# A change to a kernel

A Trainium2 kernel in raw Bass. Each change is traced through the code before it is run; then its result is given, and at the end why.

## The inputs

From the reference program:

~~~python
D_MODEL = 1024
BATCH = 1
SEQ = 512
DEPTH = 2
GRID_W = 64
WIN_ROWS = 8
WIN_COLS = 16
NA_HEADS = 16
NA_HEAD_DIM = D_MODEL // NA_HEADS
DIFF_HEADS = 8
DIFF_HEAD_DIM = D_MODEL // (2 * DIFF_HEADS)
Q_BLOCK = 128
N_BUCKETS = 32
MAX_DISTANCE = 128
N_GROUPS = 4
EXPERTS_PER_GROUP = 4
N_EXPERTS = N_GROUPS * EXPERTS_PER_GROUP
TOP_K_INNER = 2
D_EXPERT = 512
MOE_BLOCK = 256
N_MIXERS = 2
N_NA_LAYERS = (DEPTH + 1) // 2
N_DIFF_LAYERS = DEPTH // 2
RMS_EPS = 1e-6
kernel_name = 'hybrid_natten_diffattn_hmoe_encoder'
_drawn_inputs = setup_inputs
def setup_inputs(seed: int = 0) -> dict:
    key = jax.random.key(seed)
    ks = jax.random.split(key, 26)
    f32 = jnp.float32
    D = D_MODEL
    def nrm(k, shape, scale):
        return jax.random.normal(k, shape, f32) * scale
    return {
        'x': nrm(ks[0], (BATCH, SEQ, D), 1.0),
        'mix_norm_g': 1.0 + nrm(ks[1], (DEPTH, D), 0.02),
        'ffn_norm_g': 1.0 + nrm(ks[2], (DEPTH, D), 0.02),
        'na_w_qkv': nrm(ks[3], (N_NA_LAYERS, D, 3 * D), D ** -0.5),
        'na_w_o': nrm(ks[4], (N_NA_LAYERS, D, D), D ** -0.5),
        'na_q_g': 1.0 + nrm(ks[5], (N_NA_LAYERS, NA_HEAD_DIM), 0.02),
        'na_k_g': 1.0 + nrm(ks[6], (N_NA_LAYERS, NA_HEAD_DIM), 0.02),
        'na_rpb': nrm(ks[7], (N_NA_LAYERS, NA_HEADS, 2 * WIN_ROWS - 1, 2 * WIN_COLS - 1), 0.1),
        'diff_w_qkv': nrm(ks[8], (N_DIFF_LAYERS, D, 3 * D), D ** -0.5),
        'diff_w_o': nrm(ks[9], (N_DIFF_LAYERS, D, D), D ** -0.5),
        'diff_q_g': 1.0 + nrm(ks[10], (N_DIFF_LAYERS, DIFF_HEAD_DIM), 0.02),
        'diff_k_g': 1.0 + nrm(ks[11], (N_DIFF_LAYERS, DIFF_HEAD_DIM), 0.02),
        'diff_lq1': nrm(ks[12], (N_DIFF_LAYERS, DIFF_HEAD_DIM), 0.1),
        'diff_lk1': nrm(ks[13], (N_DIFF_LAYERS, DIFF_HEAD_DIM), 0.1),
        'diff_lq2': nrm(ks[14], (N_DIFF_LAYERS, DIFF_HEAD_DIM), 0.1),
        'diff_lk2': nrm(ks[15], (N_DIFF_LAYERS, DIFF_HEAD_DIM), 0.1),
        'diff_subln_g': 1.0 + nrm(ks[16], (N_DIFF_LAYERS, 2 * DIFF_HEAD_DIM), 0.02),
        'rel_bias': nrm(ks[17], (N_BUCKETS, DIFF_HEADS), 0.1),
        'router_group_w': nrm(ks[18], (DEPTH, D, N_GROUPS), D ** -0.5),
        'router_group_b': nrm(ks[19], (DEPTH, N_GROUPS), 0.01),
        'router_expert_w': nrm(ks[20], (DEPTH, D, N_EXPERTS), D ** -0.5),
        'router_expert_b': nrm(ks[21], (DEPTH, N_EXPERTS), 0.01),
        'moe_w_gate': nrm(ks[22], (DEPTH, N_EXPERTS, D, D_EXPERT), D ** -0.5),
        'moe_w_up': nrm(ks[23], (DEPTH, N_EXPERTS, D, D_EXPERT), D ** -0.5),
        'moe_w_down': nrm(ks[24], (DEPTH, N_EXPERTS, D_EXPERT, D), D_EXPERT ** -0.5),
    }
def setup_inputs(seed=0):
    import zlib
    import numpy as np
    out = dict(_drawn_inputs(seed))
    spreads = {}
    factors = {'na_k_g': 2.792,
     'diff_k_g': 2.886,
     'diff_lq2': 5.484,
     'diff_subln_g': 2.852,
     'router_group_b': 2.847}
    for name, (base, spread) in spreads.items():
        noise = np.random.default_rng([zlib.crc32(name.encode()), seed]).standard_normal(out[name].shape)
        drawn = base * np.exp(spread * noise) if base else spread * noise
        out[name] = __import__('jax').numpy.asarray(drawn.astype(out[name].dtype))
    for name, factor in factors.items():
        out[name] = (out[name] * factor).astype(out[name].dtype)
    return out
~~~

## The kernel

This version passes the check below. Parts that the changes do not touch are left out, as marked.

~~~python
import math
from collections import namedtuple
from contextlib import ExitStack, contextmanager
import numpy as np
import concourse.bass as bass
from concourse import mybir
ALU = mybir.AluOpType
ACT = mybir.ActivationFunctionType
F32 = mybir.dt.float32
F32R = mybir.dt.float32r
I32 = mybir.dt.int32
AX_X = mybir.AxisListType.X
P = 128
D = 1024
SEQ = 512
TT = SEQ // P
KD = D // P
CH = 512
GRID_W = 64
ROWS = SEQ // GRID_W
WIN_ROWS, WIN_COLS = 8, 16
# ... lines 22 to 24 left out
DIFF_HEADS = 8
N_BUCKETS, MAX_DISTANCE = 32, 128
# ... lines 27 to 32 left out
N_PARAM = 16
# ... lines 34 to 63 left out
def constants():
# ... lines 65 to 77 left out
    for n, (q0, k0) in enumerate([(0, 0), (GRID_W - TILE_COLS, GRID_W - 2 * TILE_COLS)]):
# ... lines 79 to 81 left out
        seen = (k[None, :] >= start[:, None]) & (k[None, :] < start[:, None] + WIN_COLS)
        part("mask")[:, 256 * n:256 * (n + 1)] = np.where(seen, 0, FAR)[::-1]
# ... lines 84 to 87 left out
class Seen:
    def __init__(self):
        self.n, self.extra = {}, {}
    def now(self, name):
        n = self.n.get(name, 0)
        return n + self.extra[name] if name in self.extra else n
    def next(self, name):
        n = self.now(name)
# ... lines 96 to 98 left out
    def turns(self, i, times, per):
        start = dict(self.n)
        self.extra = {k: i * v for k, v in per.items()}
        yield
        self.extra = {}
        for k in set(start) | set(self.n) | set(per):
            had = self.n.get(k, 0) - start.get(k, 0)
            assert had == per.get(k, 0), (k, had, per.get(k, 0))
            self.n[k] = start.get(k, 0) + per.get(k, 0) * times
Further = namedtuple("Further", "slots hits rows rows_read xg xT_full xT w w_used up silu hid hT_full hT "
                     "y_full y y_written y_got step one")
def build(nc, x_in, mix_g, ffn_g, na_qkv, na_o, na_qg, na_kg, na_rpb, df_qkv, df_o, df_qg, df_kg,
          lq1, lk1, lq2, lk2, subln_g, rel_bias, rg_w, rg_b, re_w, re_b, w_gate, w_up, w_down,
          const_in, bucket_in, out):
    with ExitStack() as ctx:
        def sb(name, shape, dt=F32):
            return ctx.enter_context(nc.sbuf_tensor(name, shape, dt))
# ... lines 116 to 125 left out
        def sem(name):
            return ctx.enter_context(nc.semaphore(name))
# ... lines 128 to 130 left out
        dist_bias = scratch("dist_bias", [DIFF_HEADS, 2 * SEQ])
# ... lines 132 to 135 left out
        wring = sb_with_twin("wring", [P, 3, KD * CH])
        qkv = sb_with_twin("qkv", [P, TT, 3 * D])
        hT = sb_with_twin("hT", [P, KD, SEQ])
# ... lines 139 to 147 left out
        wr = sb("wr", [P, KD, 20])
# ... lines 149 to 195 left out
        ident, before, ones, iota, mask = (view(n) for n in ("ident", "before", "ones", "iota", "mask"))
# ... lines 197 to 207 left out
        sq = work[:, 0:1024].rearrange("p (u n) -> p u n", u=2)
        xg = work[:, 0:1024]
        xT = work[:, 1024:2048].rearrange("p (k n) -> p k n", k=KD)
        xT_low = qkT[:].rearrange("p a n -> p (a n)").rearrange("p (k n) -> p k n", k=KD)
# ... lines 212 to 216 left out
        flat = qkv[:].rearrange("p t n -> p (t n)")
        y_got = flat[:, 0:8 * D].rearrange("p (t a n) -> p t a n", t=TT, a=2)
        w_up_hi = flat[:, 0:2 * KD * CH].rearrange("p (s n) -> p s n", s=2)
        w_over = flat[:, 0:3 * KD * CH].rearrange("p (s n) -> p s n", s=3)
        table = qkv[0:NG, :, D:D + 4 * TAB_R]
        flat_bias = bias[:].rearrange("p a n -> p (a n)")
        bkt = flat_bias[0:N_BUCKETS, 0:2 * SEQ]
        rpb_sb = flat_bias[0:NG, 1024:1024 + 465].rearrange("p (r c) -> p r c", r=2 * WIN_ROWS - 1)
        relb = flat_bias[0:N_BUCKETS, 1504:1504 + DIFF_HEADS]
        lvec = flat_bias[:, 1520:1520 + 4 * HD].rearrange("p (a n) -> p a n", a=4)
        lprod = o_sb[:, 0:2, 0:HD]
        dist_sb = qkT[0:DIFF_HEADS].rearrange("p a n -> p (a n)")
        psum = ctx.enter_context(nc.psum_tensor("psum", [P, 8, CH], F32))
        def bank(b, w=CH):
            return psum[:, b, 0:w]
        const_loaded, param_loaded = sem("const_loaded"), sem("param_loaded")
        x_loaded = [sem(f"x_loaded_{t}") for t in range(TT)]
        x_in_order, gain_loaded, router_loaded = sem("x_in_order"), sem("gain_loaded"), sem("router_loaded")
        squared, rstd_ready, h_ready = sem("squared"), sem("rstd_ready"), sem("h_ready")
        lam_sums, lam_exps, gains_scaled = sem("lam_sums"), sem("lam_exps"), sem("gains_scaled")
# ... lines 237 to 242 stand in the diff
        chunk_done = [sem(f"chunk_done_{s}") for s in range(3)]
        bank_full = [sem(f"bank_full_{b}") for b in range(8)]
        bank_read = [sem(f"bank_read_{b}") for b in range(8)]
        sq_ready, sq_read, norms_ready = sem("sq_ready"), sem("sq_read"), sem("norms_ready")
        qkv_ready = sem("qkv_ready")
        stage_ready = sem("stage_ready")
        q_full, k_full, oT_full = sem("q_full"), sem("k_full"), sem("oT_full")
        qT_ready, kT_ready, oT_ready = sem("qT_ready"), sem("kT_ready"), sem("oT_ready")
        scores_full, scores_taken = sem("scores_full"), sem("scores_taken")
        pT_full = [sem(f"pT_full_{n}") for n in range(2)]
        pT_taken = [sem(f"pT_taken_{n}") for n in range(2)]
        v_full, v_taken = sem("v_full"), sem("v_taken")
        v_staged, probs_ready = sem("v_staged"), sem("probs_ready")
        bias_loaded = [sem(f"bias_loaded_{n}") for n in range(4)]
        bias_masked, max_ready = sem("bias_masked"), sem("max_ready")
# ... lines 258 to 273 left out
        def qkv_use(layer, s, i):
            return per_layer[s] * layer + 1 + i
# ... lines 276 to 285 left out
        def w_cols(s):
            return wring[:, s, :].rearrange("p (k n) -> p k n", k=KD)
        w_hi = work[:, 1024:5120].rearrange("p (b n) -> p b n", b=2)
        h_tiles = h[:].rearrange("p t (k n) -> p t k n", k=KD)
        def half_chunk(s, b):
            return wring[:, s, b * 2048:(b + 1) * 2048]
        def chunk_of(layer, c):
            return (c % 3, qkv_use(layer, c % 3, c // 3)) if c < 6 else (c - 6, out_use(layer, c - 6))
        def w_rows(s):
            return wring[:, s, :].rearrange("p (k n) -> p k n", k=KF)
        qkv_w, out_w = [na_qkv[0], df_qkv[0]], [na_o[0], df_o[0]]
# ... lines 297 to 301 left out
        def _(sp):
            def load(s, use, src, k):
                if not (isinstance(use, int) and use == 1):
                    sp.wait_ge(chunk_done[s], use - 1)
                for b in range(2):
                    dst = wring[:, s, b * 2048:(b + 1) * 2048].rearrange("p (k n) -> p k n", k=k // 2)
                    sp.dma_start(dst, src[:, b * (k // 2):(b + 1) * (k // 2), :]).then_inc(w_loaded[s][b], 16)
            def cols(w, c):
                return w.rearrange("(k p) n -> p k n", p=P)[:, :, c * CH:(c + 1) * CH]
# ... lines 311 to 313 left out
                for n in range(2):
                    head = 2 * j + n
                    if head >= 4:
                        sp.wait_ge(max_ready, head - 3)
                    for masked, a, w, first in ((0, 0, 256, 0), (1, 256, 384, -TILE_COLS), (0, 640, 256, -TILE_COLS)):
                        at = (masked * NG + head) * ROWS * TAB_R + (first + COFF_PAD) * ROWS
                        sp.dma_start(na_bias[head % 4][:, a:a + w],
                                     bass.AP(rpb_table.tensor, at, [[ROWS, TILE_COLS], [TAB_R, ROWS], [1, w]])
                                     ).then_inc(bias_loaded[head % 4], 16)
            def bias_head(j):
                n = j % 2
                sp.wait_ge(max_ready, NG if j < 2 else NG + TT * (j - 1))
                sp.dma_start(bias[:, n, :], bass.AP(dist_bias.tensor, j * 2 * SEQ, [[1, P], [1, BIAS_W]])
                             ).then_inc(bias_loaded[n], 16)
            perm = x_in[0].rearrange("(r c) d -> c r d", c=GRID_W)
# ... lines 329 to 334 stand in the diff
                for b in range(2):
                    sp.dma_start(gcol[b * HD:(b + 1) * HD, n:n + 1],
                                 g[0].rearrange("(d o) -> d o", o=1)).then_inc(param_loaded, 16)
            sp.dma_start(gcol[:, 4:5], subln_g[0].rearrange("(d o) -> d o", o=1)).then_inc(param_loaded, 16)
            for n, v in enumerate((lq1, lk1, lq2, lk2)):
                sp.dma_start(lvec[:, n, :], v.to_broadcast([P, HD])).then_inc(param_loaded, 16)
            sp.dma_start(rpb_sb, na_rpb[0]).then_inc(param_loaded, 16)
            for layer in range(2):
                for i in range(2):
# ... lines 344 to 350 stand in the diff
                if layer == 0:
                    sp.wait_ge(table_written, 48)
                    bias_pair(0)
                for s in range(2):
                    load(s, out_use(layer, s), cols(out_w[layer], s), KD)
                if layer == 0:
                    sp.wait_ge(chunk_done[2], qkv_use(0, 2, 1))
                    for j in range(1, PAIRS):
                        bias_pair(j)
                else:
                    for j in range(DIFF_HEADS):
                        bias_head(j)
                def load_up(e):
                    load(0, expert_use(layer, 0, e), expert(w_gate[layer], e), KD)
                    load(1, expert_use(layer, 1, e), expert(w_up[layer], e), KD)
                def load_down(e):
                    load(2, expert_use(layer, 2, e), expert(w_down[layer], e), KF)
# ... lines 368 to 370 left out
                with sp.Fori(0, NE - 2) as i:
# ... lines 372 to 374 left out
                with sp.If(fullest(sp, layer) > P):
                    with sp.Fori(0, NE) as e:
                        sp.wait_ge(mo[layer].w_used, e + 1)
                        for n, (w, k) in enumerate(((w_gate, KD), (w_up, KD), (w_down, KF))):
# ... lines 379 to 385 left out
        def _(pool):
            seen = Seen()
            def link(ins):
                ins.then_inc(pool_step, 1)
                pool.wait_ge(pool_step, seen.next(pool_step) + 1)
# ... lines 391 to 395 left out
            def stage_heads(j, steps_before):
                if not (isinstance(j, int) and j + steps_before == 0):
                    pool.wait_ge(kT_ready, j + steps_before)
                for s in range(2):
                    pool.tensor_tensor(
                        stage[:, s].rearrange("p t (g d) -> p t g d", g=2),
                        qkv[:, :, bass.ds(j * P + s * D, P)].rearrange("p t (g d) -> p t g d", g=2),
                        rqk[:, :, s, bass.ds(2 * j, 2)].unsqueeze(3).to_broadcast([P, TT, 2, HD]),
                        ALU.mult).then_inc(stage_ready, 1)
            def stage_values(j, m, first=False):
                if not first:
                    pool.wait_ge(oT_full, j - 1)
                pool.tensor_copy(na_v[:, m], qkv[:, :, bass.ds(j * P + 2 * D, P)]).then_inc(v_staged, 1)
# ... lines 409 to 423 left out
            pool.wait_ge(param_loaded, 16 * N_PARAM)
# ... lines 425 to 434 left out
            pool.wait_ge(dist_built, 1)
            pool.dma_start(dist_bias, dist_sb).then_inc(table_written, 16)
            pool.wait_ge(const_loaded, 16)
            for layer in range(2):
# ... lines 439 to 442 left out
                if layer == 0:
# ... lines 444 to 449 left out
                    with pool.Fori(0, PAIRS // 2 - 1) as i:
# ... lines 451 to 456 left out
                else:
                    for j in range(3):
                        stage_heads(j, PAIRS)
                    with pool.Fori(0, PAIRS - 3) as i:
# ... lines 461 to 468 left out
                def gather(e):
                    if not isinstance(e, int):
                        pool.wait_ge(xT_ready, e + NE * layer)
                    pool.tensor_copy(tok_one[:], tok_row[:, bass.ds(e, 1)]).then_inc(pool_step, 1)
                    pool.wait_ge(pool_step, seen.next(pool_step) + 1)
                    pool.sem_inc(pool_waited, 1)
# ... lines 475 to 477 left out
                with pool.Fori(0, NE - 1) as i, seen.turns(i, NE - 1, {pool_step: 1}):
                    gather(i + 1)
                with pool.If(fullest(pool, layer) > P):
                    pool.wait_ge(mo[layer].rows, 1)
                    with pool.Fori(0, NE) as e:
                        with pool.Fori(0, MORE) as b:
# ... lines 484 to 488 left out
                            pool.sem_inc(pool_waited, 1)
# ... lines 490 to 510 left out
        def _(act):
            seen = Seen()
            def full(b):
                act.wait_ge(bank_full[b], seen.next(bank_full[b]) + 1)
            def read(b, ins):
                ins.then_inc(bank_read[b], 1)
                seen.next(bank_read[b])
            def both(**times):
                return {k: n for b, n in times.items() for k in (bank_full[int(b[1:])], bank_read[int(b[1:])])}
# ... lines 520 to 526 left out
            def w_high(layer, c, b):
                s, use = chunk_of(layer, c)
                act.wait_ge(w_loaded[s][b], use * 16)
                if c:
# ... lines 531 to 533 left out
                    else:
                        act.wait_ge(chunk_done[last[0]], last[1])
                act.activation(rounded(w_hi[:, b]), half_chunk(s, b), ACT.Copy).then_inc(w_hi_ready, 1)
            def norm_and_turn(n, square_ready, write=False):
                for t in range(TT + 1):
                    if t < TT:
                        act.wait_ge(*square_ready(t))
                        act.activation(h[:, t, :], x[:, t, :], ACT.Square, accum_out=sumsq[:, t:t + 1]).then_inc(squared, 1)
                    for u in {0: (), TT: (TT - 2, TT - 1)}.get(t, (t - 2,) if t > 1 else ()):
                        for b in range(2):
                            at = 2 * (u % 2) + b
                            full(at)
                            dst, src = hT[:, 4 * b:4 * b + 4, u * P:(u + 1) * P], bank(at).rearrange("p (k n) -> p k n", k=4)
                            if write:
                                read(at, act.activation(dst, src, ACT.Copy))
                            else:
                                act.activation(rounded(dst), src, ACT.Copy).then_inc(hT_hi_ready, 1)
                                seen.next(bank_read[at])
# ... lines 552 to 555 left out
            def copy_qT(layer, j, m):
                act.wait_ge(q_full, j + (PAIRS * layer + 1))
                act.activation(qk_of[layer][m][:, 0, :].rearrange("p (t n) -> p t n", t=TT), tiles_reversed(0), ACT.Copy,
                               scale=gcol[:, 2 * layer:2 * layer + 1]).then_inc(qT_ready, 1)
            def copy_pT(dst, n, count):
                act.wait_ge(pT_full[n], count)
                act.activation(dst, bank((1, 6)[n], dst.shape[-1]), ACT.Copy).then_inc(pT_taken[n], 1)
            def copy_oT(layer, j):
                act.wait_ge(oT_full, j + (PAIRS * layer + 1))
                dst = oT[:, bass.ds(j, 1), :].rearrange("p o n -> p (o n)")
                if layer == 0:
                    act.activation(dst.rearrange("p (r t c) -> p t c r", r=ROWS, t=TT),
                                   tiles_reversed(7).rearrange("p t (c r) -> p t c r", r=ROWS), ACT.Copy
                                   ).then_inc(oT_ready, 1)
                else:
                    act.activation(dst.rearrange("p (t n) -> p t n", t=TT), tiles_reversed(0), ACT.Copy,
# ... lines 572 to 574 left out
            for layer in range(2):
                norm_and_turn(2 * layer, (lambda t: (x_loaded[t], 16)) if layer == 0 else (lambda t: (x_done, t + 1)))
                act.wait_ge(h_ready, TT * (2 * layer + 1))
                load_gain(ffn_g[layer])
                if layer == 0:
                    w_high(0, 0, 0)
                    w_high(0, 0, 1)
                    act.wait_ge(param_loaded, 16 * N_PARAM)
                    for n, f in ((0, HD ** -0.5), (2, HD ** -0.5), (4, 1.0 - LAMBDA_INIT)):
                        act.activation(gcol[:, n:n + 1], gcol[:, n:n + 1], ACT.Copy, scale=f).then_inc(gains_scaled, 1)
                    act.wait_ge(lam_sums, 2)
                    act.activation(lam[:, 2:4], lam[:, 0:2], ACT.Exp).then_inc(lam_exps, 1)
                    act.wait_ge(gains_scaled, 3)
                for c in range(6):
                    if c < 5:
                        w_high(layer, c + 1, 0)
# ... lines 591 to 604 stand in the diff
                act.sem_inc(qkv_ready, 1)
                if layer == 0:
                    def copies(j, n, back=False):
                        for t in (0, 2):
                            act.wait_ge(pT_full[0], j * 4 + (2 * n + t // 2 + 1))
                            dst = p_turned(n, t)
                            act.activation(dst, bank(1, dst.shape[1] * P).rearrange("p (k n) -> p k n", n=P), ACT.Copy
                                           ).then_inc(pT_taken[0], 1)
                    def step(j, m, first=False, second=False, last=False):
                        for n in range(2):
                            if n == 0:
                                if not last:
                                    copy_qT(0, j + 1, 1 - m)
                                if not first:
                                    copies(j - 1, 1)
# ... lines 620 to 631 left out
                    with act.Fori(0, PAIRS // 2 - 2) as i:
# ... lines 633 to 638 left out
                else:
                    def copy_tile(j, t):
                        copy_pT(df_pT[:, t % 2, :], t % 2, j * 2 + (4 * PAIRS + t // 2 + 1))
                    def step(j, m, first=False, second=False, last=False):
                        for t in range(TT):
                            if t >= 2:
                                copy_tile(j, t - 2)
                            elif not first:
# ... lines 647 to 659 left out
                    with act.Fori(0, PAIRS // 2 - 2) as i:
# ... lines 661 to 669 left out
                for t in range(TT):
                    act.activation(rounded(h_tiles[:, t]), oT[:, :, t * P:(t + 1) * P], ACT.Copy
# ... lines 672 to 686 left out
                def silu_of(e):
                    act.wait_ge(chunk_done[0], expert_use(layer, 0, e))
                    act.activation(silu, bank(0), ACT.Silu).then_inc(silu_ready, 1)
                def results(e):
                    act.wait_ge(y_written, e * 16 + (NE * 16 * layer + 16))
                    full(2)
                    read(2, act.activation(y_sb[:, 0:CH], bank(2), ACT.Copy))
                    act.wait_ge(chunk_done[2], expert_use(layer, 2, e))
                    read(3, act.activation(y_sb[:, CH:D], bank(3), ACT.Copy))
                    act.wait_ge(bank_read[3], seen.now(bank_read[3]))
                    act.dma_start(y_rows[bass.ds(e * P, P)], y_sb).then_inc(y_written, 16)
                def copy_hidT():
                    full(1)
                    read(1, act.activation(hidT.rearrange("p k n -> p (k n)"), bank(1), ACT.Copy))
                def up_high(s, e):
                    for b in range(2):
                        act.wait_ge(w_loaded[s][b], (e + (per_layer[s] * (layer + 1) - NE + 1)) * 16)
                        act.activation(rounded(w_up_hi[:, s, b * 2048:(b + 1) * 2048]), half_chunk(s, b), ACT.Copy
                                       ).then_inc(up_hi_ready, 1)
                def xT_high(e):
                    for b in range(2):
                        act.wait_ge(x_turned, e * 2 + (2 * NE * layer + b + 1))
                        act.activation(rounded(xT[:, 4 * b:4 * b + 4, :].rearrange("p k n -> p (k n)")), bank(4 + b),
                                       ACT.Copy).then_inc(xT_hi_ready, 1)
# ... lines 711 to 719 left out
                if layer == 0:
                    act.sem_inc(y_written, 16)
# ... lines 722 to 725 left out
                per = both(b1=1, b2=1) | {bank_read[3]: 1}
                with act.Fori(0, NE - 2) as i, seen.turns(i, NE - 2, per):
# ... lines 728 to 730 left out
                with act.If(fullest(act, layer) > P):
                    act.sem_inc(mo[layer].y_written, 16)
                    with act.Fori(0, NE) as e:
                        with act.Fori(0, MORE) as b:
# ... lines 735 to 738 left out
                            act.activation(hidT.rearrange("p k n -> p (k n)"), bank(2), ACT.Copy
                                           ).then_inc(mo[layer].hT, 1)
                            act.wait_ge(mo[layer].y_full, q + 1)
                            act.activation(y_sb[:, 0:CH], bank(3), ACT.Copy)
                            act.activation(y_sb[:, CH:D], bank(7), ACT.Copy).then_inc(mo[layer].y, 1)
# ... lines 744 to 751 left out
        def _(dve):
            seen = Seen()
            def link(ins, step=dve_step):
                ins.then_inc(step, 1)
                dve.wait_ge(step, seen.next(step) + 1)
            def full(b, alone=False):
                dve.wait_ge(bank_full[b], seen.next(bank_full[b]) + 1)
                if alone:
                    dve.sem_inc(dve_waited, 1)
            def read(b, ins):
                ins.then_inc(bank_read[b], 1)
                seen.next(bank_read[b])
# ... lines 764 to 768 left out
            def hT_low(layer, t):
                for b in range(2):
                    at = 2 * (t % 2) + b
                    dve.wait_ge(hT_hi_ready, 8 * layer + 2 * t + b + 1)
                    dve.tensor_tensor(rounded(h_tiles[:, t, 4 * b:4 * b + 4]), bank(at).rearrange("p (k n) -> p k n", k=4),
                                      read_rounded(hT[:, 4 * b:4 * b + 4, t * P:(t + 1) * P]), ALU.subtract).then_inc(bank_read[at], 1)
# ... lines 775 to 780 left out
            def copy_kT(layer, j, m):
                dve.wait_ge(k_full, j + (PAIRS * layer + 1))
                dve.tensor_scalar(qk_of[layer][m][:, 1, :], bank(0), gcol[:, 2 * layer + 1:2 * layer + 2], None,
                                  ALU.mult).then_inc(kT_ready, 1)
            def bc(v, n):
                return v.unsqueeze(2).to_broadcast([P, v.shape[1], n])
            dve.sem_inc(sq_read, 2)
            for t in range(TT):
                norm(0, t)
                if t > 1:
                    hT_low(0, t - 2)
            hT_low(0, 2)
            hT_low(0, 3)
            w_low(0, 0, 0)
            w_low(0, 0, 1)
            dve.wait_ge(param_loaded, 16 * N_PARAM)
# ... lines 797 to 807 stand in the diff
            for layer in range(2):
                for c in range(6):
                    if c < 5:
                        w_low(layer, c + 1, 0)
                    for t in range(TT if c < 4 else 0):
                        dve.wait_ge(sq_ready, 16 * layer + 4 * c + t + 1)
                        dve.tensor_reduce(ss[:, t].rearrange("p s g -> p (s g)")[:, 8 * c:8 * c + 8],
                                          sq[:, t % 2, :].rearrange("p (g d) -> p g d", g=8), AX_X, ALU.add
# ... lines 816 to 821 stand in the diff
                        dve.tensor_scalar(flat_ss, flat_ss, 1.0 / HD, EPS, ALU.mult, ALU.add).then_inc(norms_ready, 1)
                if layer == 0:
                    def scores(j, m, n, first):
                        for t in range(TT):
                            a, z = SCORE_AT[t], SCORE_AT[t + 1]
                            if t == 0:
                                dve.wait_ge(bias_masked, j * 2 + (n + 1))
                                if not first:
                                    dve.wait_ge(pT_full[1], j * 4 + (2 * n - 2))
                            dve.wait_ge(scores_full, j * 8 + (4 * n + t + 1))
                            dve.sem_inc(dve_waited, 1)
                            dve.tensor_tensor_reduce(
                                na_s[:, n, a:z], bank(2 + t, z - a), na_bias[2 * m + n][:, BIAS_AT[t]:BIAS_AT[t] + z - a],
                                1.0, LOWEST, ALU.add, ALU.max, top[:, n, t:t + 1]).then_inc(scores_taken, 1)
                        dve.wait_ge(scores_taken, j * 8 + (4 * n + 4))
                        dve.tensor_scalar(ntop[:, n, :], top[:, n, :], -1.0, None, ALU.mult).then_inc(max_ready, 1)
# ... lines 838 to 863 left out
                    with dve.Fori(0, PAIRS // 2 - 2) as i, seen.turns(i, PAIRS // 2 - 2, {dve_step: 4}):
# ... lines 865 to 869 left out
                else:
# ... lines 871 to 879 left out
                    def scores(j, m, t):
                        for c in range(2):
                            dve.wait_ge(scores_full, j * 8 + (8 * PAIRS + 2 * t + c + 1))
                            dve.sem_inc(dve_waited, 1)
# ... lines 884 to 904 left out
                    def step(j, m, first=False, second=False, last=False):
                        dve.wait_ge(bias_loaded[m], (j - m) * 8 + (48 * PAIRS // 2 + 16))
                        for t in range(TT):
# ... lines 908 to 914 left out
                            elif not first:
# ... lines 916 to 923 left out
                    with dve.Fori(0, PAIRS // 2 - 2) as i, seen.turns(i, PAIRS // 2 - 2, {dve_step: 18}):
# ... lines 925 to 943 left out
                for n in range(2):
                    if n:
                        w_low(layer, 7, 1)
                    for t in range(TT):
                        xs = x[:, t, n * CH:(n + 1) * CH]
                        if t < TT - 1:
                            full(4 + t)
                        else:
                            dve.wait_ge(chunk_done[n], out_use(layer, n))
                        if n == 0:
                            read(4 + t, dve.tensor_tensor(xs, bank(4 + t), xs, ALU.add))
# ... lines 955 to 966 left out
                full(4)
# ... lines 968 to 981 left out
                full(5)
                rank = bank(5, 64).rearrange("p (t e) -> p t e", t=TT)
                link(dve.tensor_reduce(n_max, psum[:, 5, 64:80], AX_X, ALU.max))
# ... lines 985 to 992 left out
                full(6)
# ... lines 994 to 1014 left out
                def xT_lower(e):
                    for b in range(2):
                        dve.wait_ge(xT_hi_ready, e * 2 + (2 * NE * layer + b + 1))
                        ins = dve.tensor_tensor(rounded(xT_low[:, 4 * b:4 * b + 4, :].rearrange("p k n -> p (k n)")),
# ... lines 1019 to 1021 left out
                def hidden(e):
                    dve.wait_ge(silu_ready, e + (NE * layer + 1))
                    dve.wait_ge(chunk_done[1], expert_use(layer, 1, e))
# ... lines 1025 to 1033 left out
                with dve.Fori(0, NE - 1) as i:
                    next_expert(i + 1, lambda: hidden(i))
                hidden(NE - 1)
                with dve.If(fullest(dve, layer) > P):
# ... lines 1038 to 1055 left out
                    with dve.Fori(0, NE) as e:
                        with dve.Fori(0, MORE) as b:
# ... lines 1058 to 1082 left out
        def _(pe):
            seen = Seen()
            def wait_read(b):
                n = seen.now(bank_read[b])
                if not (isinstance(n, int) and n == 0):
                    pe.wait_ge(bank_read[b], n)
            def fill(b, counted=True):
                wait_read(b)
                if counted:
                    seen.next(bank_read[b])
            def loaded(s, b, use):
                pe.wait_ge(w_loaded[s][b], use * 16)
            def transpose_h(n, t):
                pe.wait_ge(h_ready, TT * n + t + 1)
                for b in range(2):
                    to = 2 * (t % 2) + b
                    fill(to)
                    for k in range(4):
                        at = (4 * b + k) * P
                        ins = pe.transpose(psum[:, to, k * P:(k + 1) * P], h[:, t, at:at + P], ident)
# ... lines 1103 to 1110 stand in the diff
                    pe.wait_ge(oT_split, TT * layer + t + 1)
                low = half_chunk(s, b).rearrange("p (k n) -> p k n", k=4)
                high = w_hi[:, b].rearrange("p (k n) -> p k n", k=4)
                for k in range(4):
                    turned, lying = hT[:, 4 * b + k, t * P:(t + 1) * P], h_tiles[:, t, 4 * b + k]
                    hi, lo = (lying, turned) if out_proj else (turned, lying)
                    for n, (l, r) in enumerate(((hi, high), (hi, low), (lo, high))):
                        ins = pe.matmul(bank(b0 + t), rounded(l), rounded(r[:, k, :]),
                                        start=b == 0 and k == 0 and n == 0, stop=b == 1 and k == 3 and n == 2)
# ... lines 1120 to 1126 stand in the diff
                        project_half(layer, c, s, b, t, b0)
            def route(layer, t):
                if t == 0:
                    pe.wait_ge(router_loaded, 64 * (layer + 1))
                    fill(4, counted=False)
                wait_read(2 * (t % 2) + 1)
                for k in range(KD):
                    ins = pe.matmul(psum[:, 4, t * 20:(t + 1) * 20], hT[:, k, t * P:(t + 1) * P], wr[:, k, :],
                                    start=k == 0, stop=k == KD - 1)
                if t == TT - 1:
                    ins.then_inc(bank_full[4], 1)
            def four_tiles(b, src):
                for t in range(TT):
                    ins = pe.transpose(psum[:, b, t * P:(t + 1) * P], src[:, t, :], ident)
                return ins
            def transpose_q(layer, j):
                pe.wait_ge(stage_ready, j * 2 + (2 * PAIRS * layer + 1))
                four_tiles(0, stage[:, 0]).then_inc(q_full, 1)
            def transpose_k(layer, j):
                pe.wait_ge(stage_ready, j * 2 + (2 * PAIRS * layer + 2))
                pe.wait_ge(qT_ready, j + (PAIRS * layer + 1))
                four_tiles(0, stage[:, 1]).then_inc(k_full, 1)
            def transpose_o():
# ... lines 1150 to 1170 stand in the diff
                            pe.wait_ge(kT_ready, j + 1)
                        at = n * HD
                        qk = qk_of[0][m]
                        for t in tiles:
                            k0, k1 = KEY_TILES[t]
                            if not first:
                                pe.wait_ge(scores_taken, j * 8 + (4 * n + t - 3))
                            pe.matmul(bank(2 + t, (k1 - k0) * P), qk[at:at + HD, 0, t * P:(t + 1) * P],
                                      qk[at:at + HD, 1, k0 * P:k1 * P], start=True, stop=True
                                      ).then_inc(scores_full, 1)
                    def transpose_p(j, n, tiles, first=False):
                        for t in tiles:
                            k0, k1 = KEY_TILES[t]
                            pe.wait_ge(probs_ready, j * 8 + (4 * n + t + 1))
                            if not (first and t < 2):
                                pe.wait_ge(pT_taken[t % 2], j * 4 + (2 * n + t // 2))
                            for k in range(k1 - k0):
                                a = SCORE_AT[t] + k * P
                                ins = pe.transpose(psum[:, (1, 6)[t % 2], k * P:(k + 1) * P], na_s[:, n, a:a + P], ident)
                            ins.then_inc(pT_full[t % 2], 1)
                    def times_v(j, m, n, first=False):
# ... lines 1192 to 1197 left out
                        for k, (t0, t1) in enumerate(KEY_TILES):
                            opened = [t for t in range(t0, t1) if KEY_TILES[t][0] == k]
                            for tiles in ([t for t in range(t0, t1) if t not in opened], opened):
                                if tiles:
                                    at = SCORE_AT[k] + (tiles[0] - t0) * P
                                    w = len(tiles) * P
                                    ins = pe.matmul(psum[n * HD:(n + 1) * HD, 7, tiles[0] * P:tiles[0] * P + w],
# ... lines 1205 to 1233 left out
                    with pe.Fori(0, PAIRS // 2 - 2) as i:
# ... lines 1235 to 1240 left out
                else:
# ... lines 1242 to 1250 left out
                    def transpose_p(j, t):
                        pe.wait_ge(mixed, j * TT + (t + 1))
                        pe.wait_ge(pT_taken[t % 2], j * 2 + (4 * PAIRS + t // 2))
                        for k in range(TT):
                            ins = pe.transpose(psum[:, (1, 6)[t % 2], k * P:(k + 1) * P],
                                               df_s[:, t, 0, k * P:(k + 1) * P], ident)
                        ins.then_inc(pT_full[t % 2], 1)
                    def times_v(j, t):
                        if t == 0 and not (isinstance(j, int) and j == 0):
                            pe.wait_ge(v_taken, j)
                        pe.wait_ge(pT_taken[t % 2], j * 2 + (4 * PAIRS + t // 2 + 1))
                        for k in range(TT):
                            ins = pe.matmul(psum[:, 7, t * P:(t + 1) * P], df_pT[:, t % 2, k * P:(k + 1) * P],
                                            qkv[:, k, bass.ds(j * P + 2 * D, P)], start=k == 0, stop=k == TT - 1)
                        if t == TT - 1:
                            ins.then_inc(v_full, 1)
                    def step(j, m, first=False, second=False, last=False):
                        for t in range(TT):
# ... lines 1269 to 1274 left out
                            elif not last:
# ... lines 1276 to 1278 left out
                            elif not first:
# ... lines 1280 to 1282 left out
                            elif not first:
# ... lines 1284 to 1298 left out
                    with pe.Fori(0, PAIRS // 2 - 2) as i:
# ... lines 1300 to 1314 left out
                project(layer, 6, 0, 4)
                for t in range(TT):
                    project_half(layer, 7, 1, 0, t, 4, counted=False)
                for t in range(3):
                    project_half(layer, 7, 1, 1, t, 4)
                transpose_h(2 * layer + 1, 0)
                project_half(layer, 7, 1, 1, 3, 4)
# ... lines 1322 to 1330 left out
                fill(5, counted=False)
                for t in range(TT):
                    for u in range(t + 1):
                        pe.matmul(psum[:, 5, t * NE:(t + 1) * NE], before if u == t else ones, chosen[:, u, :],
                                  start=u == 0, stop=u == t)
                for u in range(TT):
                    ins = pe.matmul(psum[:, 5, TT * NE:(TT + 1) * NE], ones, chosen[:, u, :], start=u == 0, stop=u == TT - 1)
                ins.then_inc(bank_full[5], 1)
                pe.wait_ge(hits_ready, 2 * layer + 2)
                fill(6, counted=False)
# ... lines 1341 to 1344 left out
                ins.then_inc(bank_full[6], 1)
                def transpose_x(e):
                    pe.wait_ge(xg_loaded, e * 16 + (NE * 16 * layer + 16))
                    for b in range(2):
                        for k in range(4):
                            at = (b * 4 + k) * P
                            ins = pe.transpose(psum[:, 4 + b, k * P:(k + 1) * P], xg[:, at:at + P], ident)
                        ins.then_inc(x_turned, 1)
                def up(s, b, e):
                    fill(b, counted=False)
                    high = w_up_hi[:, s].rearrange("p (k n) -> p k n", k=KD)
                    for k in range(KD):
                        if k % 4 == 0:
                            pe.wait_ge(up_split, e * 4 + (4 * NE * layer + 2 * s + k // 4 + 1))
                        for n, (l, r) in enumerate(((xT, high), (xT, w_cols(s)), (xT_low, high))):
                            ins = pe.matmul(bank(b), rounded(l[:, k, :]), rounded(r[:, k, :]),
                                            start=k == 0 and n == 0, stop=k == KD - 1 and n == 2)
                    ins.then_inc(chunk_done[s], 1)
                def transpose_hid(e):
                    pe.wait_ge(hid_ready, e + (NE * layer + 1))
                    fill(1)
                    for k in range(KF):
                        ins = pe.transpose(psum[:, 1, k * P:(k + 1) * P], hid[:, k * P:(k + 1) * P], ident)
                    ins.then_inc(bank_full[1], 1)
                def down(e):
                    wait_read(1)
                    use = expert_use(layer, 2, e)
                    for n in range(2):
                        fill(2 + n)
                        for k in range(KF):
                            if n == 0 and k % 2 == 0:
                                loaded(2, k // 2, use)
                            ins = pe.matmul(bank(2 + n), hidT[:, k, :], w_rows(2)[:, k, n * CH:(n + 1) * CH],
                                            start=k == 0, stop=k == KF - 1)
                        ins.then_inc(chunk_done[2] if n else bank_full[2], 1)
# ... lines 1380 to 1391 left out
                per = {bank_read[1]: 1, bank_read[2]: 1, bank_read[3]: 1}
                with pe.Fori(0, NE - 2) as i, seen.turns(i, NE - 2, per):
# ... lines 1394 to 1396 left out
                with pe.If(fullest(pe, layer) > P):
                    further = mo[layer]
                    pe.sem_inc(further.w_used, 1)
                    for b in range(MORE):
                        pe.wait_ge(further.hits, 2 * b + 2)
                        for a in range(2):
                            for t in range(TT):
                                ins = pe.matmul(psum[:, 6, b * NE:(b + 1) * NE], hits[a][:, t, :], tok_hot[a][:, t, :],
                                                start=a == 0 and t == 0, stop=a == 1 and t == TT - 1)
                        ins.then_inc(further.rows_read, 1)
                    with pe.Fori(0, NE) as e:
                        with pe.Fori(0, MORE) as b:
                            q = e * MORE + b
                            pe.wait_ge(further.xg, q * 16 + 16)
                            for k in range(KD):
                                ins = pe.transpose(psum[:, 4 + k // 4, k % 4 * P:(k % 4 + 1) * P],
# ... lines 1413 to 1416 left out
                            for n in range(2):
                                for k in range(KD):
                                    ins = pe.matmul(bank(n), xT[:, k, :], w_over[:, n, k * CH:(k + 1) * CH],
                                                    start=k == 0, stop=k == KD - 1)
                            ins.then_inc(further.up, 1)
                            pe.wait_ge(further.hid, q + 1)
                            for k in range(KF):
                                ins = pe.transpose(psum[:, 2, k * P:(k + 1) * P], hid[:, k * P:(k + 1) * P], ident)
                            ins.then_inc(further.hT_full, 1)
                            pe.wait_ge(further.hT, q + 1)
                            for n in range(2):
                                for k in range(KF):
                                    at = k * D + n * CH
                                    ins = pe.matmul(bank(7 if n else 3), hidT[:, k, :], w_over[:, 2, at:at + CH],
# ... lines 1431 to 1433 left out
                        pe.sem_inc(further.w_used, 1)
# ... lines 1435 to 1449 left out
~~~

## The check

Each version is built for the chip and then run in the instruction-level simulator with its race detector on. The run must end, and the outputs must be finite and agree with the reference within bounds. A version can fail by a data race, a semaphore race, a deadlock, NaN or inf, wrong values, a read of memory that it has not written, or a refusal by the build. The simulator fills memory that was never written with NaN and refuses most reads of bytes that still belong to an earlier tile. The race detector takes semaphore waits and drains, with what follows from them, as order. Queue order serves between TensorE's matmuls and transposes, except in the row-tile case below; on another engine it does not order a compute instruction's write after an earlier compute instruction's read, whatever the distance. It also counts as data races, when nothing orders them, two engines on one PSUM bank and 32-partition quadrant, reads included; two matmuls from different row tiles of one tiling mode into one bank and quadrant; and two Pool instructions in which different Q7 cores both read or both write the same 16 partitions, the cores being counted from each operand's start partition. A wait on an engine's compute instruction covers its earlier compute instructions. Most reads of SBUF or PSUM bytes last written under another tensor's name are refused, padding included.

## Change 1, to the kernel above

~~~diff
--- before.py
+++ after.py
@@ -237,6 +237,7 @@
         dist_built, table_written = sem("dist_built"), sem("table_written")
         w_loaded = [[sem(f"w_loaded_{s}{b}") for b in range(2)] for s in range(3)]
         w_hi_ready, w_split, half_done = sem("w_hi_ready"), sem("w_split"), sem("half_done")
+        first_full, first_read = sem("first_full"), sem("first_read")
         up_hi_ready, up_split = sem("up_hi_ready"), sem("up_split")
         x_turned, xT_hi_ready = sem("x_turned"), sem("xT_hi_ready")
         hT_hi_ready, oT_hi_ready, oT_split = sem("hT_hi_ready"), sem("oT_hi_ready"), sem("oT_split")
@@ -329,6 +330,7 @@
             for t in range(TT):
                 sp.dma_start(x[:, t, :], perm[t * TILE_COLS:(t + 1) * TILE_COLS]).then_inc(x_loaded[t], 16)
             sp.dma_start(cst[:], const_in).then_inc(const_loaded, 16)
+            load(0, 1, cols(qkv_w[0], 0), KD)
             sp.dma_start(bkt, bucket_in).then_inc(param_loaded, 16)
             sp.dma_start(relb, rel_bias).then_inc(param_loaded, 16)
             for n, g in enumerate((na_qg, na_kg, df_qg, df_kg)):
@@ -344,7 +346,8 @@
                     for s in range(3):
                         if layer and i == 0 and s == 1:
                             sp.wait_ge(y_loaded[TT - 1], 32)
-                        load(s, qkv_use(layer, s, i), cols(qkv_w[layer], 3 * i + s), KD)
+                        if (layer, i, s) != (0, 0, 0):
+                            load(s, qkv_use(layer, s, i), cols(qkv_w[layer], 3 * i + s), KD)
                     if layer == 0 and i == 0:
                         sp.wait_ge(h_ready, TT)
                         sp.dma_start(x[:], x_in[0].rearrange("(t p) d -> p t d", p=P)).then_inc(x_in_order, 16)
@@ -591,14 +594,21 @@
                     if layer == 0 and c == 2:
                         act.wait_ge(table_written, 48)
                     for t in range(TT):
-                        if t < TT - 1:
-                            full(t)
+                        b = t if c else TT + t
+                        if t == TT - 1:
+                            act.wait_ge(chunk_done[c % 3], qkv_use(layer, c % 3, c // 3))
+                        elif c:
+                            full(b)
                         else:
-                            act.wait_ge(chunk_done[c % 3], qkv_use(layer, c % 3, c // 3))
+                            act.wait_ge(first_full, 3 * layer + t + 1)
                         if c < 4:
                             act.wait_ge(sq_read, 16 * layer + 4 * c + t + 1)
-                            act.activation(sq[:, t % 2, :], bank(t), ACT.Square).then_inc(sq_ready, 1)
-                        read(t, act.activation(qkv[:, t, c * CH:(c + 1) * CH], bank(t), ACT.Copy))
+                            act.activation(sq[:, t % 2, :], bank(b), ACT.Square).then_inc(sq_ready, 1)
+                        copy = act.activation(qkv[:, t, c * CH:(c + 1) * CH], bank(b), ACT.Copy)
+                        if c:
+                            read(b, copy)
+                        else:
+                            copy.then_inc(first_read, 1)
                     if c < 5:
                         w_high(layer, c + 1, 1)
                 act.wait_ge(bank_read[3], seen.now(bank_read[3]))
@@ -797,11 +807,6 @@
             for n in range(2):
                 dve.tensor_tensor_reduce(lprod[:, n], lvec[:, 2 * n], lvec[:, 2 * n + 1], 1.0, 0.0, ALU.mult, ALU.add,
                                          lam[:, n:n + 1]).then_inc(lam_sums, 1)
-            for n in range(2):
-                full(4 + n)
-                read(4 + n, dve.tensor_copy(dist_sb[:, n * CH:(n + 1) * CH], psum[0:DIFF_HEADS, 4 + n, :]))
-            dve.wait_ge(bank_read[5], seen.now(bank_read[5]))
-            dve.sem_inc(dist_built, 1)
             dve.wait_ge(lam_exps, 1)
             link(dve.tensor_tensor(negl, lam[:, 3:4], lam[:, 2:3], ALU.subtract))
             link(dve.tensor_scalar(negl, negl, -LAMBDA_INIT, None, ALU.add))
@@ -816,6 +821,12 @@
                                           ).then_inc(sq_read, 1)
                     if c < 5:
                         w_low(layer, c + 1, 1)
+                    if layer == 0 and c == 1:
+                        for n in range(2):
+                            full(4 + n)
+                            read(4 + n, dve.tensor_copy(dist_sb[:, n * CH:(n + 1) * CH], psum[0:DIFF_HEADS, 4 + n, :]))
+                        dve.wait_ge(bank_read[5], seen.now(bank_read[5]))
+                        dve.sem_inc(dist_built, 1)
                     if c == 3:
                         dve.wait_ge(sq_read, 2 + 16 * (layer + 1))
                         flat_ss = ss[:].rearrange("p t s g -> p (t s g)")
@@ -1103,8 +1114,9 @@
                     ins.then_inc(bank_full[to], 1)
             def project_half(layer, c, s, b, t, b0, counted=True):
                 out_proj = isinstance(c, int) and c >= 6
+                first = isinstance(c, int) and c == 0
                 if b == 0:
-                    fill(b0 + t, counted=counted)
+                    fill(b0 + t, counted=counted and not first)
                 if t == 0:
                     pe.wait_ge(w_split, c * 2 + (16 * layer + b + 1))
                 if out_proj and b == 0:
@@ -1120,7 +1132,7 @@
                 if b == 0 and t == TT - 1:
                     ins.then_inc(half_done, 1)
                 if b == 1:
-                    ins.then_inc(chunk_done[s] if t == TT - 1 else bank_full[b0 + t], 1)
+                    ins.then_inc(chunk_done[s] if t == TT - 1 else first_full if first else bank_full[b0 + t], 1)
             def project(layer, c, s, b0):
                 for b in range(2):
                     for t in range(TT):
@@ -1150,21 +1162,29 @@
                 four_tiles(0, o_sb).then_inc(oT_full, 1)
             pe.wait_ge(const_loaded, 16)
             for layer in range(2):
+                ahead = (TT, 2)[layer]
+                for t in range(ahead):
+                    transpose_h(2 * layer, t)
                 for t in range(TT):
-                    transpose_h(2 * layer, t)
-                if layer == 0:
-                    pe.wait_ge(param_loaded, 16 * N_PARAM)
-                    for n in range(2):
-                        fill(4 + n)
-                        pe.matmul(psum[0:DIFF_HEADS, 4 + n, :], relb, bkt[:, n * CH:(n + 1) * CH], start=True,
-                                  stop=True).then_inc(bank_full[4 + n], 1)
+                    for b in range(2):
+                        wait_read(2 * (t % 2) + b)
+                    project_half(layer, 0, 0, 0, t, TT)
+                    if t + ahead < TT:
+                        transpose_h(2 * layer, t + ahead)
+                for t in range(TT):
+                    project_half(layer, 0, 0, 1, t, TT)
+                for c in range(1, 6):
+                    project(layer, c, c % 3, 0)
+                    if layer == 0 and c == 1:
+                        pe.wait_ge(param_loaded, 16 * N_PARAM)
+                        for n in range(2):
+                            pe.wait_ge(first_read, n + 1)
+                            fill(4 + n)
+                            pe.matmul(psum[0:DIFF_HEADS, 4 + n, :], relb, bkt[:, n * CH:(n + 1) * CH], start=True,
+                                      stop=True).then_inc(bank_full[4 + n], 1)
                 for b in range(8):
                     wait_read(b)
-                with pe.Fori(0, 2) as i, seen.turns(i, 2, {bank_read[b]: 3 for b in range(4)}):
-                    for s in range(3):
-                        project(layer, i * 3 + s, s, 0)
-                for b in range(8):
-                    wait_read(b)
+                pe.wait_ge(first_read, TT * (layer + 1))
                 if layer == 0:
                     def scores(j, m, n, tiles, first=False):
                         if n == 0 and 0 in tiles:
~~~

### Trace

1. The hunks in order.
- Two semaphores are added, `first_full` and `first_read`.
- SP issues `load(0, 1, cols(qkv_w[0], 0), KD)` right after the constants. It touches wring slot 0 and `w_loaded[0][*]`.
- The later load loop skips (0, 0, 0).
- ACT reads chunk 0 from banks 4..7, waits on `first_full` for t = 0..2 and increments `first_read`. Chunks 1..5 keep banks 0..3.
- DVE's dist copy from banks 4 and 5 into `dist_sb` (qkT) moves from before the loop to layer 0, c == 1, together with `sem_inc(dist_built, 1)`.
- PE's `project_half` does not count chunk 0 fills and signals `first_full`.
- PE interleaves chunk 0 with `transpose_h`, unrolls chunks 1..5, moves the dist matmuls after chunk 1, drops one set of `wait_read` and adds `pe.wait_ge(first_read, TT * (layer + 1))`.

2. SP load. `load` with use 1 takes no wait, and slot 0 has no earlier user. The loop skips exactly that tuple, so `w_loaded[0][b]` gets 16 once, as `qkv_use(0, 0, 0)` = 1 expects. The next load into slot 0 has use 2 and waits for `chunk_done[0]` >= 1, which chunk 0's b = 1, t = 3 still increments. `load` and `cols` are defined above, and `qkv_w` before the block. The sixteen param DMAs are unchanged in number.

3. Counts of `first_full`. Per layer PE increments it at b = 1 for t = 0, 1, 2, giving 3. ACT waits 1, 2, 3 in layer 0 and 4, 5, 6 in layer 1. For t = 3 ACT waits on `chunk_done[0]`. `first_read` gets four per layer, and PE waits for 4 and 8. Only one engine increments each, so no foreign increment can meet a wait.

4. Counts of the bank semaphores. For bank 0 in layer 0, transposes t = 0, 2 give 2 of `bank_full` and chunks 1..5 give 5. ACT calls `full(0)` twice in `norm_and_turn` and five times for c = 1..5. `bank_read[0]` gets 2 from `hT_low` and 5 from ACT; PE's `seen` counts 2 + 5 through `fill`. For bank 3, ACT's `seen` is 2 + 5 and the real increments are 2 + 5, so `act.wait_ge(bank_read[3], ...)` is met exactly by the last copy. `qkv_ready` after it also covers the chunk 0 copies, which are earlier on ACT. Bank 3's `bank_full` gets only the transposes, as ACT takes. The old Fori declared 3 per turn, and it is gone together with its counts.

5. Are hT and the low part in h ready for chunk 0? `project_half(…, t, TT)` reads hT tile t and `h_tiles[:, t]`. `wait_read(2 * (t % 2) + b)` precedes it. In layer 0 all four transposes are issued, so bank 0's count is 2 and covers tiles 0 and 2. In layer 1, `ahead` = 2: at t = 0 the count covers tile 0. `transpose_h(2)` comes after and raises the count, so at t = 2 the wait covers tile 2; the same holds for 1 and 3 on banks 2 and 3. `bank_read` comes from DVE's subtraction, which waited for `hT_hi_ready` from ACT, so both halves are ordered. ACT writing hT tile 2 meanwhile touches other columns than tile 0's.

6. Does the interleaving close a cycle in layer 1? PE at t = 0 needs `w_split` >= 17 before it transposes tile 2. ACT's `copy` for tile 2 waits for that transpose. So `w_high(1, 0, 0)` and `w_low(1, 0, 0)` have to come ahead of the tile 2 work. On ACT, no printed line between `norm_and_turn(2, …)` and the chunk loop makes `w_high(1, 0, *)`: that pair stands under `if layer == 0`, and the loop begins at c + 1 = 1. It must therefore lie before, in lines left out at the end of layer 0. DVE's place for `w_low(1, 0, *)` is in lines 1058 to 1082, left out. If it stood after `hT_low(1, 2)`, PE and DVE would hang. The printed code leaves that open; the choice `(TT, 2)[layer]` fits an order where the split comes first, since layer 0, whose printed `w_low(0, 0, *)` comes after `hT_low(0, 3)`, gets 4. For layer 0 no transpose waits on `w_split`, so no cycle exists.

7. Weight split order inside chunk 0. All b = 0 tiles come first, `half_done` rises at t = 3, then b = 1 ends in `chunk_done[0]`. ACT's `w_high(layer, 1, 0)` comes after `norm_and_turn`, whose transposes 2 and 3 PE issues before t = 3 of b = 0, so nothing is held. The order of `half_done` increments is unchanged, so the unseen half count keeps its meaning.

8. PSUM banks 4..7. In layer 0 nothing used them before. Chunk 0 accumulates there while transposes go to banks 0..3, so neither group clears the other's bits (the Trainium skill's PSUM page: `first_mm` clears one bank). For layer 1 the earlier users include the router, expert transposes, the experts' up projection into bank 6, chunk 7 and the overflow path. DVE's own reads precede its `h_ready`, for which `transpose_h(2, 0)` waits. ACT's reads of banks 4, 5 precede `xT_hi_ready`, on which DVE waited before later work. ACT's `further.y` reads feed the results that enter x before `h_ready`. Counted reads are covered by `wait_read(4 + t)`.

9. Dist matmuls. `fill(4 + n)` has count 0, but `first_read >= n + 1` means ACT's copy of tile n is complete, and the Square before it. Bank 4 then goes to DVE: `full(4)` = 1, the first `bank_full[4]` increment, since chunk 0 used `first_full`. bkt and relb in the bias buffer are overwritten only after `table_written` 48, which follows `dist_built`.

10. Cycle through `table_written`? ACT at c = 2 waits 48. This needs Pool's DMA, then `dist_built`, then DVE at c = 1 after `w_low(0, 2, 1)`. That needs ACT's `w_high(0, 2, 1)` at the end of c = 1, already issued. PE's dist follows chunk 1 and needs only `first_read` 2 and params. ACT's `w_high(0, 3, 0)` before the wait needs chunk 2's first half, whose `w_split` 5 precedes the dist copy on DVE and whose bank fills need c = 1 reads. The chain ends.

11. Buffers around it. ACT writes qkv columns 0..1023 for c = 0, 1, while the table begins at column D = 1024, still behind the wait. `dist_sb` is read by Pool's DMA before ACT passes c = 2, hence before any `copy_qT`; DVE's `copy_kT` follows through `qT_ready` and `k_full`. In layer 1 the qkv write of chunk 0 comes after ACT's `h_ready` wait, behind y_got's readers.

12. Attention start. The scores use banks 2..5 without a first wait; the `wait_read(b)` loop covers dist (count 1 on 4 and 5) and chunks, and `first_read` 4 or 8 covers banks 6 and 7. The later out projection fills bank 4 after `bank_read[4]` >= 1, and DVE's `full(4)` then expects 2, which agrees.

13. Weighing. No printed line gives a fault. The riskiest new access is the write of dist into bank 4 or 5 after ACT's chunk 0 read, closed by `pe.wait_ge(first_read, n + 1)`. The remaining risk is a layer 1 hang over the unseen place of `w_low(1, 0, *)`. The forecast is a pass.

Verdict before the run: it passes the check (chance of passing: 83 in 100).

### Result

The version passed the check.

## Why change 1 passed

A near version deadlocked:

~~~text
DeadlockException: Deadlock detected!
simulate(): machine quiescent with 45 timeline(s) still parked — deadlock:
  core 0 I-2112: parked on SemWait { wait: SyncWait { sync_type: semaphore, id: 132, ant_name: Some("hT_hi_ready"), wait_mode: sem_ge_imm, wait_value: Some(5), wait_reg: None }, receive_overhead_ns: 7 }
  core 0 I-3789: parked on SemWait { wait: SyncWait { sync_type: semaphore, id: 124, ant_name: Some("w_split"), wait_mode: sem_ge_imm, wait_value: Some(1), wait_reg: None }, receive_overhead_ns: 29 }
[cut]
~~~

From that version to this one:

~~~diff
--- before.py
+++ after.py
@@ -1163,12 +1163,13 @@
             pe.wait_ge(const_loaded, 16)
             for layer in range(2):
-                transpose_h(2 * layer, 0)
-                transpose_h(2 * layer, 1)
+                ahead = (TT, 2)[layer]
+                for t in range(ahead):
+                    transpose_h(2 * layer, t)
                 for t in range(TT):
                     for b in range(2):
                         wait_read(2 * (t % 2) + b)
                     project_half(layer, 0, 0, 0, t, TT)
-                    if t + 2 < TT:
-                        transpose_h(2 * layer, t + 2)
+                    if t + ahead < TT:
+                        transpose_h(2 * layer, t + ahead)
                 for t in range(TT):
                     project_half(layer, 0, 0, 1, t, TT)
~~~

The delicate place is where PE stops for the weight split between transposes. In layer 0 DVE runs `hT_low(0, 2)` and `hT_low(0, 3)` before `w_low(0, 0, 0)`, and `project_half(layer, 0, 0, 0, 0, TT)` waits for `w_split` >= 0 * 2 + (0 + 0 + 1) = 1. Tiles 2 and 3 must therefore be transposed before that wait. `ahead = (TT, 2)[layer]` issues all four in layer 0.

The near version issued only tiles 0 and 1 first. Its I-3789 is parked on `w_split` >= 1. I-2112 is parked on `hT_hi_ready` >= 5, which is 8 * 0 + 2 * 2 + 0 + 1, the first wait of `hT_low(0, 2)`. ACT raises that count only after PE transposes tile 2, which stood behind PE's wait: a cycle. The message prints no engine names, but the two values match these waits.

In layer 1 two tiles suffice only if the first half of the chunk 0 split, `w_low(1, 0, 0)`, precedes the tile 2 work. Those DVE lines are not printed; the completed run shows that the order holds. The rule that decides the case, each engine's stream stopping at an unmet semaphore wait, comes from the code and the message. The Trainium skill's architecture page agrees: each engine has its own stream, synchronized only through semaphores.

On a chip. No chip run of this version is shown, and a pass in the simulator leaves that open.

The trace in hindsight. The forecast was right. Step 6 decided it: it asked whether PE's `w_split` wait closes a cycle with the later transposes, noted that layer 0's `w_low(0, 0, *)` comes after `hT_low(0, 3)` and "gets 4", and concluded that layer 0 has no cycle. The cycle it asked about is the one that the near version had in layer 0.

Recounted: `w_split` 17 is 0 * 2 + 16 + 0 + 1; bank 0 gets 2 + 5 = 7; the param DMAs are 2 + 8 + 1 + 4 + 1 = 16.

Step 6's layer 1 half rested on left-out lines 1058 to 1082 and on ACT lines at the end of layer 0. The pass settles that doubt for the simulator. Step 8's account of the earlier users of banks 4 to 7 also leaned partly on unprinted lines.

To carry over. When matmuls that wait on a split are moved between transposes on TensorE, check for each layer whether the engine that produces the split first consumes transposes issued behind that wait.
